# A change to a kernel

A Trainium2 kernel in Tile. Each change is traced through the code before it is run; then its result is given, and at the end why.

## The inputs

From the reference program:

~~~python
D_MODEL = 2048
BATCH = 1
SEQ = 512
DEPTH = 1
DEC_BATCH = 1
DEC_SEQ = 64
PAST_LEN = 256
CHUNK = 64
N_PAST_CHUNKS = 8
ATTN_WINDOW = N_PAST_CHUNKS * CHUNK
BAND = ATTN_WINDOW + CHUNK
D_ATTN = D_MODEL // 2
HEAD_DIM = 128
N_HEADS_A = D_ATTN // HEAD_DIM
D_GMLP = D_MODEL - D_ATTN
N_GROUPS_B = 8
GROUP_DIM_B = D_GMLP // N_GROUPS_B
GMLP_CHUNK = 128
REL_CLIP = 128
D_FF = ((8 * D_MODEL // 3 + 127) // 128) * 128
CONV_W = 3
D_IN = 3 * D_ATTN + 2 * D_GMLP
EPS = 1e-6
NEG_INF = -1e30
kernel_name = "hymba_chunk_attn_gmlp_convffn_step"
_drawn_inputs = setup_inputs
def setup_inputs(seed: int = 0) -> dict:
    key = jax.random.key(seed)
    ks = jax.random.split(key, 24)
    f = jnp.float32
    nrm = lambda i, shape, s: (jax.random.normal(ks[i], shape, f) * s)
    w_cache = min(ATTN_WINDOW, PAST_LEN)
    return {
        "x_prompt": nrm(0, (BATCH, SEQ, D_MODEL), 1.0),
        "x_sample": nrm(1, (DEC_BATCH, DEC_SEQ, D_MODEL), 1.0),
        "cache_attn_k": nrm(2, (DEPTH, DEC_BATCH, w_cache, N_HEADS_A, HEAD_DIM), 1.0),
        "cache_attn_v": nrm(3, (DEPTH, DEC_BATCH, w_cache, N_HEADS_A, HEAD_DIM), 1.0),
        "state_ffn_conv": nrm(4, (DEPTH, DEC_BATCH, CONV_W - 1, D_FF), 1.0),
        "norm_mix_g": 1.0 + nrm(5, (DEPTH, D_MODEL), 0.02),
        "w_in": nrm(6, (DEPTH, D_MODEL, D_IN), D_MODEL ** -0.5),
        "q_norm_g": 1.0 + nrm(7, (DEPTH, HEAD_DIM), 0.02),
        "k_norm_g": 1.0 + nrm(8, (DEPTH, HEAD_DIM), 0.02),
        "rel_bias_table": nrm(9, (DEPTH, N_HEADS_A, 2 * REL_CLIP + 1), 0.1),
        "gmlp_ln_g": 1.0 + nrm(10, (DEPTH, GROUP_DIM_B), 0.02),
        "gmlp_ln_b": nrm(11, (DEPTH, GROUP_DIM_B), 0.02),
        "gmlp_w_s": nrm(12, (DEPTH, N_GROUPS_B, GMLP_CHUNK, GMLP_CHUNK), GMLP_CHUNK ** -0.5),
        "gmlp_b_s": 1.0 + nrm(13, (DEPTH, N_GROUPS_B, GMLP_CHUNK), 0.02),
        "w_out": nrm(14, (DEPTH, D_MODEL, D_MODEL), D_MODEL ** -0.5),
        "norm_ffn_g": 1.0 + nrm(15, (DEPTH, D_MODEL), 0.02),
        "w_up": nrm(16, (DEPTH, D_MODEL, 2 * D_FF), D_MODEL ** -0.5),
        "ffn_conv_w": nrm(17, (DEPTH, CONV_W, D_FF), CONV_W ** -0.5),
        "ffn_conv_b": nrm(18, (DEPTH, D_FF), 0.02),
        "w_down": nrm(19, (DEPTH, D_FF, D_MODEL), D_FF ** -0.5),
    }
def setup_inputs(seed=0):
    import zlib
    import numpy as np
    out = dict(_drawn_inputs(seed))
    spreads = {}
    factors = {'q_norm_g': 8.0,
     'k_norm_g': 2.699,
     'rel_bias_table': 7.716,
     'gmlp_b_s': 6.009,
     'norm_ffn_g': 2.753,
     'ffn_conv_b': 5.901,
     'cache_attn_k': 8.0,
     'cache_attn_v': 8.0}
    for name, (base, spread) in spreads.items():
        noise = np.random.default_rng([zlib.crc32(name.encode()), seed]).standard_normal(out[name].shape)
        drawn = base * np.exp(spread * noise) if base else spread * noise
        out[name] = __import__('jax').numpy.asarray(drawn.astype(out[name].dtype))
    for name, factor in factors.items():
        out[name] = (out[name] * factor).astype(out[name].dtype)
    return out
~~~

## The kernel

This version passes the check below. Lines that stand in the diff are not repeated here, as marked.

~~~python
from contextlib import ExitStack
import concourse.bass as bass
import concourse.tile as tile
from concourse import mybir
from concourse.masks import make_identity
from concourse._compat import with_exitstack
F32 = mybir.dt.float32
F32R = mybir.dt.float32r
AF = mybir.ActivationFunctionType
ALU = mybir.AluOpType
AX = mybir.AxisListType
PSUM = bass.MemoryType.PSUM
P = 128
DM = 2048
KT = DM // P
SEQ = 512
NS = 64
T = SEQ + NS
HF = T // 2
NH = 8
NG = 8
DA = 1024
DFF = 5504
NF = DFF // P
CACHE = 256
# ... lines 26 to 32 stand in the diff
C_QG = C_GF + KT
C_KG = C_QG + 1
C_CW = C_KG + 1
C_CB = C_CW + 3 * NF
# ... lines 37 to 59 stand in the diff
    outp.append((ms, units_of(ms, k16, 6)))
    outp += [([("o", i)], units_of([("o", i)], k16, 8)) for i in range(3, KT)]
    ffn = []
    ups = []
    f0 = 0
    bounds = []
    for n in FFN_GROUPS:
        bounds.append((f0, f0 + n))
        f0 += n
    order = []
    for gi, (a, b) in enumerate(bounds):
        for j in range(a, b):
            order += [("a", j), ("g", j)]
            if j == a and gi > 0:
                order.append(("D", gi - 1))
    order.append(("D", len(bounds) - 1))
    i = 0
    while i < len(order):
        kind, j = order[i]
        if kind == "D":
            fk = list(range(*bounds[j]))
            m0 = 0
            if j == len(bounds) - 1:
                ms = [("d", m, j) for m in range(3)]
                ffn.append((ms, units_of(ms, fk, 6)))
                m0 = 3
            for m in range(m0, KT):
                ffn.append(([("d", m, j)], units_of([("d", m, j)], fk, 8)))
            i += 1
        elif i == 0:
            ms = order[:3]
            ffn.append((ms, units_of(ms, k16, 6)))
            i = 3
        else:
            ffn.append(([order[i]], units_of([order[i]], k16, 8)))
            i += 1
    return heads, gm, outp, ffn
COLBASE = {"q": 0, "k": DA, "v": 2 * DA, "u": 3 * DA, "b": 4 * DA}
@with_exitstack
def layer(ctx: ExitStack, tc: tile.TileContext, xT, wst, cst, strip, ckT, cv, gws, cstate,
          yT, kTo, vTo, convo, gvo):
    nc = tc.nc
    nc.scalar.preload_act_table_set("natural_log_exp_and_others")
    const = ctx.enter_context(tc.tile_pool(name="const", bufs=1))
# ... lines 104 to 113 stand in the diff
    ones_f = const.tile([P, P], F32, name="ones_f")
    ones = const.tile([P, P], F32R, name="ones")
    mhalf = const.tile([P, 8], F32, name="mhalf")
    qgs = const.tile([P, 1], F32, name="qgs")
    rx = const.tile([P, T], F32, name="rx")
    acc = const.tile([P, T], F32, name="acc")
    def col(c, n=1):
        return cs[:, c:c + n]
    def big(name):
        return tmpp.tile([P, 640], F32, tag="tmp", name=name)
    def small(name, n=8):
# ... lines 125 to 130 stand in the diff
    def load_split(n, name):
        raw = wpool.tile([P, 8 * P], F32, tag="raw", name=f"raw_{name}")
        hi = wpool.tile([P, 8 * P], F32R, tag="hi", name=f"hi_{name}")
        lo = wpool.tile([P, 8 * P], F32R, tag="lo", name=f"lo_{name}")
        w = n * P
        src = wst[woff[0]:woff[0] + P * w].rearrange("(p c) -> p c", p=P)
        woff[0] += P * w
        nc.sync.dma_start(raw[:, :w], src)
        nc.scalar.copy(hi[:, :w], raw[:, :w])
        nc.vector.tensor_tensor(lo[:, :w], raw[:, :w], f(hi[:, :w]), ALU.subtract)
# ... lines 141 to 155 stand in the diff
                first = m not in seen
                seen.add(m)
                fin = kt == last[m]
                for (w, x, st, sp) in ((wh, xh, first, False), (wh, xl, False, False),
                                       (wl, xh, False, fin)):
# ... lines 161 to 184 stand in the diff
        t = big(f"nw_{name}")[:, :T]
        nc.vector.tensor_tensor(t, y, y, ALU.mult)
        nc.vector.scalar_tensor_tensor(t, t, -0.5, a, ALU.mult, ALU.mult)
        nc.vector.scalar_tensor_tensor(y, t, 1.5, y, ALU.add, ALU.mult)
    def split(src, hi, lo):
        nc.scalar.copy(hi, src)
        nc.vector.tensor_tensor(lo, src, f(hi), ALU.subtract)
    XH, XL = [None] * KT, [None] * KT
# ... lines 193 to 202 stand in the diff
        nc.vector.scalar_tensor_tensor(XL[kt], x, col(C_GM + kt), f(XH[kt]),
                                       ALU.mult, ALU.subtract)
        add_squares(x, kt, "x")
    def add_squares(x, kt, name):
        if kt == 0:
            nc.scalar.activation(acc, x, AF.Square)
        else:
            sq = big(f"sq{name}_{kt}")[:, :T]
            nc.scalar.activation(sq, x, AF.Square)
            nc.gpsimd.tensor_tensor(acc, acc, sq, ALU.add)
    load_x(0)
    make_identity(nc, ident)
# ... lines 215 to 354 stand in the diff
        nc.sync.dma_start(gw, gws[g])
        ws = gw[:, :256].rearrange("p (a t) -> p a t", a=2)
        nc.gpsimd.affine_select(ws, ws, pattern=[[0, 2], [1, P]], compare_op=ALU.is_ge,
                                fill=0.0, base=0, channel_multiplier=-1)
# ... lines 359 to 372 stand in the diff
            bs = small(f"bs_{g}_{t}", 6)
            nc.vector.bn_stats(bs, vn[:, t, :])
            nc.vector.bn_aggr(mv[:, 2 * t:2 * t + 2], bs)
        nc.vector.tensor_scalar(rs[:, :5], mv[:, 1:10:2], EPS, None, ALU.add)
        nc.gpsimd.tensor_tensor(rs[:, :5], rs[:, :5], mhalf[:, :5], ALU.pow)
        for t in range(5):
            nc.vector.tensor_scalar(vn[:, t, :], vn[:, t, :], mv[:, 2 * t:2 * t + 1],
                                    rs[:, t:t + 1], ALU.subtract, ALU.mult)
        nc.vector.tensor_tensor(vn, vn, col(C_LG, P).unsqueeze(1).broadcast_to([P, 5, P]),
                                ALU.mult)
# ... lines 383 to 401 stand in the diff
        nc.scalar.activation(u, u, AF.Gelu)
        nc.vector.tensor_tensor(u, u, VS.pop(g), ALU.mult)
        ch = pC.tile([P, T], F32R, tag="C", name=f"gh_{g}")
# ... lines 405 to 414 stand in the diff
        nc.sync.dma_start(xr, xT[m])
        Y[m] = pA.tile([P, T], F32, tag="A", name=f"y_{m}")
        nc.vector.tensor_tensor(v2(Y[m]), half(ps), v2(xr), ALU.add)
        HH[m] = pA.tile([P, T], F32R, tag="A", name=f"hh_{m}")
        nc.scalar.activation(HH[m], Y[m], AF.Identity, scale=col(C_GF + m))
        add_squares(Y[m], m, "h")
    for grp in out_plan:
# ... lines 422 to 428 stand in the diff
    ACT = {}
    SILU = {}
    def up_a(j, ps):
        e = big(f"e_{j}")
        nc.gpsimd.memset(e[:, 0:2], 0.0)
        nc.gpsimd.tensor_copy(e[:, 514:516], convst[:, j, :])
        nc.vector.tensor_tensor(e[:, 2:2 + HF], ps[:, 0, :HF], rx[:, :HF], ALU.mult)
        nc.vector.tensor_tensor(e[:, 2 + HF:514], ps[:, 1, :SEQ - HF], rx[:, HF:SEQ], ALU.mult)
        nc.vector.tensor_tensor(e[:, 516:580], ps[:, 1, SEQ - HF:HF], rx[:, SEQ:], ALU.mult)
        nc.gpsimd.tensor_copy(conv_new[:, j, 0:2], e[:, 512:514])
        nc.gpsimd.tensor_copy(conv_new[:, j, 2:4], e[:, 578:580])
        t = big(f"cv_{j}")[:, :578]
        nc.vector.tensor_scalar(t, e[:, 0:578], col(C_CW + j), col(C_CB + j), ALU.mult, ALU.add)
        nc.vector.scalar_tensor_tensor(t, e[:, 1:579], col(C_CW + NF + j), t, ALU.mult, ALU.add)
        nc.vector.scalar_tensor_tensor(t, e[:, 2:580], col(C_CW + 2 * NF + j), t,
                                       ALU.mult, ALU.add)
        nc.scalar.activation(t, t, AF.Silu)
        SILU[j] = t
    def up_g(j, ps):
        g = big(f"g_{j}")[:, :T]
        nc.vector.tensor_tensor(v2(g), half(ps), v2(rx), ALU.mult)
        t = SILU.pop(j)
        nc.vector.tensor_tensor(g[:, :SEQ], g[:, :SEQ], t[:, :SEQ], ALU.mult)
        nc.vector.tensor_tensor(g[:, SEQ:], g[:, SEQ:], t[:, 514:578], ALU.mult)
        ch = pC.tile([P, T], F32R, tag="C", name=f"fh_{j}")
        cl = pC.tile([P, T], F32R, tag="C", name=f"fl_{j}")
        split(g, ch, cl)
        ACT[j] = (ch, cl)
    def down(m, gi, ps):
# ... lines 458 to 470 stand in the diff
            elif m[0] == "g":
                up_g(m[1], ps[m])
            else:
                down(m[1], m[2], ps[m])
    nc.sync.dma_start(convo, conv_new)
def kernel(x_prompt, x_sample, cache_attn_k, cache_attn_v, state_ffn_conv, norm_mix_g, w_in,
           q_norm_g, k_norm_g, rel_bias_table, gmlp_ln_g, gmlp_ln_b, gmlp_w_s, gmlp_b_s, w_out,
           norm_ffn_g, w_up, ffn_conv_w, ffn_conv_b, w_down):
    import numpy as np
    import concourse.bacc as bacc
    from concourse.bass_utils import run_bass_kernel_spmd
    def a(x):
        return np.asarray(x)
    xT = np.concatenate([a(x_prompt)[0], a(x_sample)[0]], axis=0).T.reshape(KT, P, T)
    wi = a(w_in)[0].reshape(KT, P, -1)
    wo = a(w_out)[0].reshape(KT, P, -1)
    wu = a(w_up)[0].reshape(KT, P, -1)
    wd = a(w_down)[0].reshape(NF, P, -1)
    def wtile(m, kt):
        kind, i = m[0], m[1]
        if kind == "o":
            w, c = wo, i * P
        elif kind == "a":
            w, c = wu, i * P
        elif kind == "g":
            w, c = wu, DFF + i * P
        elif kind == "d":
            w, c = wd, i * P
        else:
            w, c = wi, COLBASE[kind] + i * P
        return w[kt, :, c:c + P]
    parts = []
    for phase in plan():
        for ms, units in phase:
            for u in units:
                parts.append(np.concatenate([wtile(m, kt) for m, kt in u], axis=1).ravel())
    wst = np.concatenate(parts)
    cst = np.concatenate([
        a(norm_mix_g)[0].reshape(KT, P).T, a(norm_ffn_g)[0].reshape(KT, P).T,
        a(q_norm_g)[0][:, None], a(k_norm_g)[0][:, None],
        a(ffn_conv_w)[0].reshape(3 * NF, P).T, a(ffn_conv_b)[0].reshape(NF, P).T,
        np.tile(a(gmlp_ln_g)[0][None, :], (P, 1)), np.tile(a(gmlp_ln_b)[0][None, :], (P, 1)),
    ], axis=1)
    rel = 384 + np.arange(P)[:, None] - np.arange(512)[None, :]
    strip = a(rel_bias_table)[0][:, np.clip(rel, -128, 128) + 128]
    ckT = a(cache_attn_k)[0, 0].transpose(1, 2, 0)
    cv = a(cache_attn_v)[0, 0].reshape(2, P, NH, P).transpose(2, 1, 0, 3)
    wsT = a(gmlp_w_s)[0].transpose(0, 2, 1)
    gws = np.zeros((NG, P, 384), wsT.dtype)
    gws[:, :, :P] = wsT
    gws[:, 64:, P + 64:2 * P] = wsT[:, :64, :64]
    gws[:, :, 2 * P:] = a(gmlp_b_s)[0][:, None, :]
    cstate = a(state_ffn_conv)[0, 0].reshape(2, NF, P).transpose(2, 1, 0)
    ins = dict(xT=xT, wst=wst, cst=cst, strip=strip, ckT=ckT, cv=cv, gws=gws, cstate=cstate)
    outs = dict(yT=(KT, P, T), kTo=(NH, P, T), vTo=(NH, P, T), convo=(P, NF, 4), gvo=(NG, 64, P))
    nc = bacc.Bacc("TRN2", target_bir_lowering=False, num_devices=1)
    args, arrays = [], {}
    for n, x in ins.items():
        arrays[n] = np.ascontiguousarray(x)
        args.append(nc.dram_tensor(n, arrays[n].shape, mybir.dt.from_np(arrays[n].dtype),
                                   kind="ExternalInput").ap())
    for n, s in outs.items():
        args.append(nc.dram_tensor(n, s, F32, kind="ExternalOutput").ap())
    with tile.TileContext(nc) as tc:
        layer(tc, *args)
    r = run_bass_kernel_spmd(nc, [arrays], core_ids=[0]).results[0]
    y = np.asarray(r["yT"]).reshape(DM, T).T
    ko = np.asarray(r["kTo"]).transpose(2, 0, 1)
    vo = np.asarray(r["vTo"]).transpose(2, 0, 1)
    co = np.asarray(r["convo"]).transpose(2, 1, 0).reshape(4, DFF)
    go = np.asarray(r["gvo"]).transpose(1, 0, 2).reshape(NS, NG * P)
    def c(x):
        return np.ascontiguousarray(x)
    return (c(y[:SEQ])[None], c(y[SEQ:])[None],
            c(ko[:SEQ])[None, None], c(vo[:SEQ])[None, None], c(co[:2])[None, None],
            c(ko[SEQ:])[None, None], c(vo[SEQ:])[None, None], c(go)[None, None],
            c(co[2:])[None, None])
~~~

## The check

Each version is built for the chip and then run in the instruction-level simulator with its race detector on. The run must end, and the outputs must be finite and agree with the reference within bounds. A version can fail by a data race, a semaphore race, a deadlock, NaN or inf, wrong values, a read of memory that it has not written, or a refusal by the build. The simulator fills memory that was never written with NaN and refuses most reads of bytes that still belong to an earlier tile. Tile gives a tile its slot at its first write; tiles of one tag take their slots in the order in which the code first writes them, while other ready work may be reordered; a deadlock over slots is found when the kernel is built. The race detector takes semaphore waits and drains, with what follows from them, as order. Queue order serves between TensorE's matmuls and transposes, except in the row-tile case below; on another engine it does not order a compute instruction's write after an earlier compute instruction's read, whatever the distance. It also counts as data races, when nothing orders them, two engines on one PSUM bank and 32-partition quadrant, reads included; two matmuls from different row tiles of one tiling mode into one bank and quadrant; and two Pool instructions in which different Q7 cores both read or both write the same 16 partitions, the cores being counted from each operand's start partition. A wait on an engine's compute instruction covers its earlier compute instructions. Most reads of SBUF or PSUM bytes last written under another tensor's name are refused, padding included.

## Change 1, to the kernel above

~~~diff
--- before.py
+++ after.py
@@ -26,7 +26,14 @@
 EPS = 1e-6
 NEG = -1e30
 FFN_GROUPS = [7, 6, 6, 6, 6, 6, 6]
-TW = 580
+W_V = 3
+W_STAT = 7
+W_Q = 14
+W_Q0 = 12
+W_K = 8
+W_A = 3
+W_RX = 38
+W_LN = 16
 TOK0 = [0, 128, 256, 384, 448]
 C_GM = 0
 C_GF = C_GM + KT
@@ -37,23 +44,28 @@
 C_LG = C_CB + NF
 C_LB = C_LG + P
 C_N = C_LB + P
-def units_of(ms, kts, per):
+def units_of(ms, kts, per, head=()):
     flat = [(m, kt) for kt in kts for m in ms]
-    return [flat[i:i + per] for i in range(0, len(flat), per)]
+    out, i = [], 0
+    for n in head:
+        out.append(flat[i:i + n])
+        i += n
+    return out + [flat[j:j + per] for j in range(i, len(flat), per)]
 def plan():
     k16 = list(range(KT))
     heads = []
     for h in range(NH):
         ms = [("v", h), ("k", h), ("q", h)]
         if h == 0:
-            heads.append((ms, units_of(ms, k16, 6)))
+            ms = [("k", h), ("q", h), ("v", h)]
+            heads.append((ms, units_of(ms, k16, 6, (3, 3))))
         else:
             heads += [([m], units_of([m], k16, 8)) for m in ms]
     gm = []
-    seq = [("b", 0)]
-    for g in range(1, NG):
-        seq += [("b", g), ("u", g - 1)]
-    seq.append(("u", NG - 1))
+    seq = [("b", 0), ("b", 1), ("b", 2)]
+    for g in range(3, NG):
+        seq += [("u", g - 3), ("b", g)]
+    seq += [("u", NG - 3), ("u", NG - 2), ("u", NG - 1)]
     gm = [([m], units_of([m], k16, 8)) for m in seq]
     outp = []
     ms = [("o", i) for i in range(3)]
@@ -104,10 +116,12 @@
     wpool = ctx.enter_context(tc.tile_pool(name="wpool", bufs=3))
     pA = ctx.enter_context(tc.tile_pool(name="pA", bufs=2 * KT))
     pB = ctx.enter_context(tc.tile_pool(name="pB", bufs=2 * NH))
-    tmpp = ctx.enter_context(tc.tile_pool(name="tmpp", bufs=6))
-    pmain = ctx.enter_context(tc.tile_pool(name="pmain", bufs=3, space=PSUM))
+    tmpp = ctx.enter_context(tc.tile_pool(name="tmpp", bufs=7))
+    pmain = ctx.enter_context(tc.tile_pool(name="pmain", bufs=2, space=PSUM))
+    pflex = ctx.enter_context(tc.tile_pool(name="pflex", bufs=1, space=PSUM))
     pmisc = ctx.enter_context(tc.tile_pool(name="pmisc", bufs=2, space=PSUM))
     cs = const.tile([P, C_N], F32, name="cs")
+    nc.sync.dma_start(cs[:, :2 * KT], cst[:, :2 * KT])
     convst = const.tile([P, NF, 2], F32, name="convst")
     conv_new = const.tile([P, NF, 4], F32, name="conv_new")
     ident = const.tile([P, P], F32, name="ident")
@@ -125,6 +139,21 @@
         return tmpp.tile([P, n], F32, tag="small", name=name, bufs=12)
     def misc(name):
         return pmisc.tile([P, 512], F32, tag="misc", name=name)
+    def flex(name):
+        return pflex.tile([P, 2, 512], F32, tag="flex", name=name)
+    clock = [0]
+    pending = []
+    def spawn(gen, wait):
+        pending.append([clock[0] + wait, gen])
+    def tick():
+        clock[0] += 1
+        due = [p for p in pending if p[0] <= clock[0]]
+        if due:
+            p = min(due, key=lambda q: q[0])
+            try:
+                p[0] = clock[0] + next(p[1])
+            except StopIteration:
+                pending.remove(p)
     def f(ap):
         return ap.bitcast(F32)
     woff = [0]
@@ -141,15 +170,18 @@
         return hi, lo
     def products(group, operand, pre=None):
         ms, units = group
-        ps = {m: pmain.tile([P, 2, 512], F32, tag="main",
-                            name="ps_" + "_".join(str(i) for i in m)) for m in ms}
+        ps = {}
+        for i, m in enumerate(ms):
+            name = "ps_" + "_".join(str(c) for c in m)
+            ps[m] = (pmain.tile([P, 2, 512], F32, tag="main", name=name) if i < 2 else flex(name))
         last = {m: units and [kt for u in units for (mm, kt) in u if mm == m][-1] for m in ms}
         seen = set()
         for ui, u in enumerate(units):
+            if pre is not None:
+                for kt in sorted({kt for _, kt in u}):
+                    pre(kt)
             hi, lo = load_split(len(u), "_".join(str(i) for i in u[0][0]) + f"_{ui}")
             for ti, (m, kt) in enumerate(u):
-                if pre is not None:
-                    pre(kt)
                 xh, xl = operand(kt)
                 wh = hi[:, ti * P:(ti + 1) * P]
                 wl = lo[:, ti * P:(ti + 1) * P]
@@ -161,24 +193,22 @@
                     for j in range(2):
                         nc.tensor.matmul(ps[m][:, j, :HF], w, x[:, j * HF:(j + 1) * HF],
                                          start=st, stop=sp)
+                tick()
         return ps
     def v2(ap):
         return ap.rearrange("p (j c) -> p j c", j=2)
     def half(ps):
         return ps[:, :, :HF]
-    def colsum(src, name):
+    def parts(src, name):
         sh = tmpp.tile([P, 640], F32R, tag="tmp", name=f"sh_{name}")[:, :T]
         sl = tmpp.tile([P, 640], F32R, tag="tmp", name=f"sl_{name}")[:, :T]
-        nc.scalar.copy(sh, src)
-        nc.vector.tensor_tensor(sl, src, f(sh), ALU.subtract)
-        out = []
+        split(src, sh, sl)
+        return sh, sl
+    def colsum(sp, out):
         for j in range(2):
-            m = misc(f"cs{j}_{name}")
             c = slice(j * HF, (j + 1) * HF)
-            nc.tensor.matmul(m[:, :HF], ones, sh[:, c], start=True, stop=False)
-            nc.tensor.matmul(m[:, :HF], ones, sl[:, c], start=False, stop=True)
-            out.append(m[:, :HF])
-        return out
+            nc.tensor.matmul(out[j], ones, sp[0][:, c], start=True, stop=False)
+            nc.tensor.matmul(out[j], ones, sp[1][:, c], start=False, stop=True)
     def rsqrt(a, y, name):
         nc.scalar.activation(y, a, AF.Ln)
         nc.scalar.activation(y, y, AF.Exp, scale=-0.5)
@@ -193,10 +223,8 @@
     def load_x(kt):
         if XH[kt] is not None:
             return
-        x = big(f"x_{kt}")[:, :T]
+        x = pB.tile([P, T], F32, tag="B", name=f"x_{kt}")
         nc.sync.dma_start(x, xT[kt])
-        if kt == 0:
-            nc.gpsimd.dma_start(cs, cst)
         XH[kt] = pA.tile([P, T], F32R, tag="A", name=f"xh_{kt}")
         XL[kt] = pA.tile([P, T], F32R, tag="A", name=f"xl_{kt}")
         nc.scalar.activation(XH[kt], x, AF.Identity, scale=col(C_GM + kt))
@@ -215,140 +243,149 @@
     nc.gpsimd.memset(ones_f, 1.0)
     nc.vector.tensor_copy(ones, ones_f)
     nc.gpsimd.memset(mhalf, -0.5)
-    nc.gpsimd.dma_start(convst, cstate)
+    nc.sync.dma_start(cs[:, 2 * KT:], cst[:, 2 * KT:])
+    nc.sync.dma_start(convst, cstate)
     nc.vector.tensor_scalar(qgs, col(C_QG), P ** -0.5, None, ALU.mult)
     def rms_scale(dst, name, epsm=None):
+        sp = parts(acc, name)
+        yield 4
+        m = [misc(f"cs{j}_{name}") for j in range(2)]
+        colsum(sp, [x[:, :HF] for x in m])
         a = big(f"ms_{name}")[:, :T]
-        for j, m in enumerate(colsum(acc, name)):
-            nc.vector.tensor_scalar(a[:, j * HF:(j + 1) * HF], m, 1.0 / DM, EPS,
+        for j in range(2):
+            nc.vector.tensor_scalar(a[:, j * HF:(j + 1) * HF], m[j][:, :HF], 1.0 / DM, EPS,
                                     ALU.mult, ALU.add)
         if epsm is not None:
             nc.vector.tensor_scalar(epsm, a, EPS, None, ALU.mult)
         rsqrt(a, dst, name)
     heads_plan, gm_plan, out_plan, ffn_plan = plan()
-    heads_plan, gm_plan = list(heads_plan), list(gm_plan)
     def x_op(kt):
         return XH[kt], XL[kt]
     CAT = [None] * KT
-    with tc.tile_pool(name="pH", bufs=1) as pH:
+    def follow(gen):
+        spawn(gen, next(gen))
+    def flush():
+        while pending:
+            tick()
+    head_stack = ExitStack()
+    pH = head_stack.enter_context(tc.tile_pool(name="pH", bufs=1))
+    if True:
         epsm = pH.tile([P, T], F32, name="epsm")
-        def normed(ps, g, dst, name):
+        def normed(ps, g, name):
             raw = big(f"raw_{name}")[:, :T]
             nc.scalar.copy(v2(raw), half(ps))
             sq = big(f"sq_{name}")[:, :T]
             nc.scalar.activation(sq, raw, AF.Square)
-            a = big(f"a_{name}")[:, :T]
-            for j, m in enumerate(colsum(sq, name)):
-                c = slice(j * HF, (j + 1) * HF)
-                nc.vector.scalar_tensor_tensor(a[:, c], m, 1.0 / P, epsm[:, c],
-                                               ALU.mult, ALU.add)
-            rsqrt(a, sq, name)
-            nc.vector.scalar_tensor_tensor(dst, raw, g, sq, ALU.mult, ALU.mult)
+            sp = parts(sq, name)
+            yield W_STAT
+            m = flex(f"cs_{name}")
+            colsum(sp, [m[:, j, :HF] for j in range(2)])
+            nc.vector.scalar_tensor_tensor(v2(sq), half(m), 1.0 / P, v2(epsm),
+                                           ALU.mult, ALU.add)
+            y = big(f"rs_{name}")[:, :T]
+            rsqrt(sq, y, name)
+            nc.vector.scalar_tensor_tensor(raw, raw, g, y, ALU.mult, ALU.mult)
+            return raw
+        VN, KK, QQ = {}, {}, {}
         def v_post(h, ps):
             vt = big(f"vt_{h}")[:, :T]
             nc.vector.tensor_tensor(v2(vt), half(ps), v2(rx), ALU.mult)
             nc.sync.dma_start(vTo[h], vt)
             vn = pH.tile([P, 7, P], F32, tag="vn", name=f"vn_{h}", bufs=2)
+            VN[h] = vn
             nc.sync.dma_start(vn[:, 5:7, :], cv[h])
-            m = misc(f"vtr_{h}")
-            for t in range(4):
+            yield W_V
+            m = flex(f"vtr_{h}").rearrange("p j c -> p (j c)")
+            for t in range(5):
                 nc.tensor.transpose(m[:, t * P:(t + 1) * P], vt[:, TOK0[t]:TOK0[t] + P], ident)
-            nc.scalar.copy(vn[:, 0:4, :], m.rearrange("p (t d) -> p t d", t=4))
-            m = misc(f"vts_{h}")
-            nc.tensor.transpose(m[:, :P], vt[:, TOK0[4]:TOK0[4] + P], ident)
-            nc.scalar.copy(vn[:, 4, :], m[:, :P])
-            return vn
+            nc.scalar.copy(vn[:, 0:5, :].rearrange("p t d -> p (t d)"), m[:, :640])
         def k_post(h, ps):
-            kn = big(f"kn_{h}")[:, :T]
-            normed(ps, col(C_KG), kn, f"k{h}")
+            kn = yield from normed(ps, col(C_KG), f"k{h}")
             nc.sync.dma_start(kTo[h], kn)
+            yield W_K
             kh = pH.tile([P, T + CACHE], F32R, tag="kh", name=f"kh_{h}")
             kl = pH.tile([P, T + CACHE], F32R, tag="kl", name=f"kl_{h}")
             ck = pH.tile([P, CACHE], F32, tag="ck", name=f"ck_{h}")
             nc.sync.dma_start(ck, ckT[h])
+            split(kn, kh[:, :T], kl[:, :T])
             split(ck, kh[:, T:], kl[:, T:])
-            split(kn, kh[:, :T], kl[:, :T])
-            return kh, kl
+            KK[h] = (kh, kl)
         def q_post(h, ps):
-            qn = big(f"qn_{h}")[:, :T]
-            normed(ps, qgs, qn, f"q{h}")
+            qn = yield from normed(ps, qgs, f"q{h}")
             qh = pH.tile([P, T], F32R, tag="qh", name=f"qh_{h}")
             ql = pH.tile([P, T], F32R, tag="ql", name=f"ql_{h}")
             split(qn, qh, ql)
-            return qh, ql
-        def attend(h, vn, kh, kl, qh, ql):
+            QQ[h] = (qh, ql)
+            yield W_Q
+            yield from attend(h)
+        def attend(h):
+            vn, (kh, kl), (qh, ql) = VN.pop(h), KK.pop(h), QQ.pop(h)
             sb = pH.tile([P, 512], F32, tag="strip", name=f"strip_{h}", bufs=2)
             nc.sync.dma_start(sb, strip[h])
             nc.gpsimd.memset(sb[0:64, 448:512], NEG)
-            pt = pH.tile([P, 4, 512], F32, tag="pt", name=f"pt_{h}")
-            pts = pH.tile([P, 3, P], F32, tag="pts", name=f"pts_{h}")
-            def scores(t, k0, n, name):
+            pt = pH.tile([P, 13, P], F32, tag="pt", name=f"pt_{h}")
+            blk = [0, 1, 3, 6, 10]
+            S = {}
+            def scores(t):
+                name = f"{h}_{t}"
+                k0, n = (0, max(P * (t + 1), 256)) if t < 4 else (SEQ, NS + CACHE)
                 m = misc(f"sc_{name}")
                 q0 = TOK0[t]
                 for i, (a, b) in enumerate(((qh, kh), (qh, kl), (ql, kh))):
                     nc.tensor.matmul(m[:, :n], a[:, q0:q0 + P], b[:, k0:k0 + n],
                                      start=(i == 0), stop=(i == 2))
-                return m
-            def softmax(s, name):
+                s = pH.tile([P, 512], F32, tag="s", name=f"s_{name}", bufs=2)
+                S[t] = s
+                if t < 4:
+                    n = P * (t + 1)
+                    nc.vector.tensor_tensor(s[:, :n], m[:, :n], sb[:, 512 - n:], ALU.add)
+                    s = s[:, :n]
+                else:
+                    nc.gpsimd.memset(s[:, 0:64], 0.0)
+                    nc.vector.tensor_tensor(s[:, 64:128], m[:, 0:64], sb[:, 448:512], ALU.add)
+                    nc.vector.tensor_tensor(s[:, 128:384], m[:, 64:320], sb[:, 192:448], ALU.add)
+                    s = s[:, 64:384]
                 st = small(f"st_{name}")
                 nc.vector.tensor_reduce(st[:, 0:1], s, axis=AX.X, op=ALU.max, negate=True)
                 nc.scalar.activation(s, s, AF.Exp, bias=st[:, 0:1], accum_out=st[:, 1:2])
                 nc.vector.reciprocal(st[:, 2:3], st[:, 1:2])
                 nc.vector.tensor_scalar(s, s, st[:, 2:3], None, ALU.mult)
-            for t in range(4):
-                name = f"{h}_{t}"
-                n = P * (t + 1)
-                m = scores(t, 0, max(n, 256), name)
-                s = pH.tile([P, 512], F32, tag="s", name=f"s_{name}", bufs=2)
-                nc.vector.tensor_tensor(s[:, :n], m[:, :n], sb[:, 512 - n:], ALU.add)
-                softmax(s[:, :n], name)
-                m = misc(f"ptr_{name}")
-                for j in range(t + 1):
+            def turn(t):
+                s = S.pop(t)
+                m = misc(f"ptr_{h}_{t}")
+                n = t + 1 if t < 4 else 3
+                for j in range(n):
                     nc.tensor.transpose(m[:, j * P:(j + 1) * P], s[:, j * P:(j + 1) * P], ident)
-                nc.scalar.copy(pt[:, 0:t + 1, t * P:(t + 1) * P],
-                               m[:, :n].rearrange("p (j c) -> p j c", c=P))
-            name = f"{h}_s"
-            m = scores(4, SEQ, NS + CACHE, name)
-            s = pH.tile([P, 512], F32, tag="s", name=f"s_{name}", bufs=2)
-            nc.gpsimd.memset(s[:, 0:64], 0.0)
-            nc.vector.tensor_tensor(s[:, 64:128], m[:, 0:64], sb[:, 448:512], ALU.add)
-            nc.vector.tensor_tensor(s[:, 128:384], m[:, 64:320], sb[:, 192:448], ALU.add)
-            softmax(s[:, 64:384], name)
-            m = misc(f"ptr_{name}")
-            for j in range(3):
-                nc.tensor.transpose(m[:, j * P:(j + 1) * P], s[:, j * P:(j + 1) * P], ident)
-            nc.scalar.copy(pts, m[:, :384].rearrange("p (j c) -> p j c", c=P))
+                nc.scalar.copy(pt[:, blk[t]:blk[t] + n, :].rearrange("p j c -> p (j c)"),
+                               m[:, :n * P])
+            for step in ((scores, 0), (scores, 4), (turn, 0), (scores, 1), (turn, 4), (scores, 2),
+                         (turn, 1), (scores, 3), (turn, 2), None, (turn, 3), None):
+                if step is not None:
+                    step[0](step[1])
+                yield W_A
             ch = pB.tile([P, T], F32R, tag="B", name=f"ch_{h}")
             cl = pB.tile([P, T], F32R, tag="B", name=f"cl_{h}")
             CAT[h] = (ch, cl)
-            m = misc(f"pvs_{h}")
-            for i in range(3):
-                nc.tensor.matmul(m[:, :P], vn[:, 4 + i, :], pts[:, i, :],
-                                 start=(i == 0), stop=(i == 2))
-            split(m[:, 64:P], ch[:, SEQ:], cl[:, SEQ:])
-            m = misc(f"pv_{h}")
-            for i in range(4):
-                nc.tensor.matmul(m[:, i * P:], vn[:, i, :], pt[:, i, i * P:],
-                                 start=(i == 0), stop=(i == 3))
-            split(m, ch[:, :SEQ], cl[:, :SEQ])
-        pre = load_x
-        for h in range(NH):
-            ps = {}
-            if h == 0:
-                ps.update(products(heads_plan.pop(0), x_op, pre))
-                rms_scale(rx, "x", epsm)
-            if h > 0:
-                ps.update(products(heads_plan.pop(0), x_op))
-            vn = v_post(h, ps[("v", h)])
-            if h > 0:
-                ps.update(products(heads_plan.pop(0), x_op))
-            kh, kl = k_post(h, ps[("k", h)])
-            if h > 0:
-                ps.update(products(heads_plan.pop(0), x_op))
-            qh, ql = q_post(h, ps[("q", h)])
-            attend(h, vn, kh, kl, qh, ql)
-        assert not heads_plan
-    pC = ctx.enter_context(tc.tile_pool(name="pC", bufs=2 * NG + 1))
+            m = flex(f"pv_{h}")
+            for t in range(5):
+                n = t + 1 if t < 4 else 3
+                out = m[:, 0, t * P:(t + 1) * P] if t < 4 else m[:, 1, :P]
+                for j in range(n):
+                    nc.tensor.matmul(out, vn[:, j if t < 4 else 4 + j, :], pt[:, blk[t] + j, :],
+                                     start=(j == 0), stop=(j == n - 1))
+            split(m[:, 0, :], ch[:, :SEQ], cl[:, :SEQ])
+            split(m[:, 1, 64:P], ch[:, SEQ:], cl[:, SEQ:])
+        spawn(rms_scale(rx, "x", epsm), W_RX)
+        first = True
+        for grp in heads_plan:
+            ps = products(grp, x_op, load_x if first else None)
+            first = False
+            for m in grp[0]:
+                gen = {"v": v_post, "k": k_post, "q": q_post}[m[0]](m[1], ps[m])
+                if len(grp[0]) > 1 and m[0] == "q":
+                    spawn(gen, W_Q0)
+                else:
+                    follow(gen)
     VS = {}
     def gate_v(g, ps):
         gw = big(f"gw_{g}")[:, :384]
@@ -359,14 +396,12 @@
         gv = big(f"gv_{g}")[:, :T]
         nc.vector.tensor_tensor(v2(gv), half(ps), v2(rx), ALU.mult)
         nc.scalar.activation(gv, gv, AF.Gelu)
+        yield W_V
         vn = big(f"gn_{g}").rearrange("p (t c) -> p t c", c=P)
-        m = misc(f"gtr_{g}")
-        for t in range(4):
+        m = flex(f"gtr_{g}").rearrange("p j c -> p (j c)")
+        for t in range(5):
             nc.tensor.transpose(m[:, t * P:(t + 1) * P], gv[:, TOK0[t]:TOK0[t] + P], ident)
-        nc.scalar.copy(vn[:, 0:4, :], m.rearrange("p (t d) -> p t d", t=4))
-        m = misc(f"gts_{g}")
-        nc.tensor.transpose(m[:, :P], gv[:, TOK0[4]:TOK0[4] + P], ident)
-        nc.scalar.copy(vn[:, 4, :], m[:, :P])
+        nc.scalar.copy(vn.rearrange("p t c -> p (t c)"), m[:, :640])
         mv = small(f"mv_{g}", 16)
         rs = small(f"rs_{g}")
         for t in range(5):
@@ -383,19 +418,19 @@
         nc.vector.tensor_tensor(vn, vn, col(C_LB, P).unsqueeze(1).broadcast_to([P, 5, P]),
                                 ALU.add)
         nc.sync.dma_start(gvo[g], vn[64:P, 4, :])
+        yield W_LN
         vs = big(f"vs_{g}")[:, :T]
         VS[g] = vs
-        m = misc(f"sg_{g}")
+        m = flex(f"sg_{g}")
         for t in range(4):
-            nc.tensor.matmul(m[:, t * P:(t + 1) * P], vn[:, t, :], gw[:, :P],
+            nc.tensor.matmul(m[:, 0, t * P:(t + 1) * P], vn[:, t, :], gw[:, :P],
                              start=True, stop=True)
+        nc.tensor.matmul(m[:, 1, :P], vn[:, 4, :], gw[:, P:2 * P], start=True, stop=True)
         bsp = gw[:, 256:384]
         nc.vector.tensor_tensor(vs[:, :SEQ].rearrange("p (t c) -> p t c", t=4),
-                                m.rearrange("p (t c) -> p t c", t=4),
+                                m[:, 0, :].rearrange("p (t c) -> p t c", t=4),
                                 bsp.unsqueeze(1).broadcast_to([P, 4, P]), ALU.add)
-        m = misc(f"sgs_{g}")
-        nc.tensor.matmul(m[:, :P], vn[:, 4, :], gw[:, P:2 * P], start=True, stop=True)
-        nc.vector.tensor_tensor(vs[:, SEQ:], m[:, 64:P], bsp[:, :64], ALU.add)
+        nc.vector.tensor_tensor(vs[:, SEQ:], m[:, 1, 64:P], bsp[:, :64], ALU.add)
     def gate_u(g, ps):
         u = big(f"u_{g}")[:, :T]
         nc.vector.tensor_tensor(v2(u), half(ps), v2(rx), ALU.mult)
@@ -405,10 +440,18 @@
         cl = pC.tile([P, T], F32R, tag="C", name=f"gl_{g}")
         split(u, ch, cl)
         CAT[NH + g] = (ch, cl)
-    for grp in gm_plan:
+    pC = None
+    for i, grp in enumerate(gm_plan):
         (kind, g), = grp[0]
         ps = products(grp, x_op)[(kind, g)]
-        (gate_v if kind == "b" else gate_u)(g, ps)
+        if i == 2:
+            flush()
+            head_stack.close()
+            pC = ctx.enter_context(tc.tile_pool(name="pC", bufs=2 * NG + 1))
+        if kind == "b":
+            follow(gate_v(g, ps))
+        else:
+            gate_u(g, ps)
     HH, HL, Y = [None] * KT, [None] * KT, [None] * KT
     def out_post(m, ps):
         xr = big(f"xr_{m}")[:, :T]
@@ -422,7 +465,9 @@
         ps = products(grp, lambda kt: CAT[kt])
         for m in grp[0]:
             out_post(m[1], ps[m])
-    for m in range(KT):
+    def load_hl(m):
+        if HL[m] is not None:
+            return
         HL[m] = pB.tile([P, T], F32R, tag="B", name=f"hl_{m}")
         nc.vector.scalar_tensor_tensor(HL[m], Y[m], col(C_GF + m), f(HH[m]),
                                        ALU.mult, ALU.subtract)
@@ -458,13 +503,11 @@
         nc.vector.tensor_tensor(v2(Y[m]), half(ps), v2(Y[m]), ALU.add)
         if gi == len(FFN_GROUPS) - 1:
             nc.sync.dma_start(yT[m], Y[m])
-    scaled = False
-    for grp in ffn_plan:
+    spawn(rms_scale(rx, "h"), 6)
+    for i, grp in enumerate(ffn_plan):
         kind = grp[0][0][0]
-        ps = products(grp, (lambda kt: ACT[kt]) if kind == "d" else (lambda kt: (HH[kt], HL[kt])))
-        if not scaled:
-            rms_scale(rx, "h")
-            scaled = True
+        ps = products(grp, (lambda kt: ACT[kt]) if kind == "d" else (lambda kt: (HH[kt], HL[kt])),
+                      load_hl if i == 0 else None)
         for m in grp[0]:
             if m[0] == "a":
                 up_a(m[1], ps[m])
~~~

### Trace

1. The diff, hunk by hunk.
- Constants: `W_*` yield delays replace `TW`.
- `units_of`/`plan`: head 0 becomes k, q, v, two units of 3 tiles first; the gMLP order becomes b0, b1, b2, u0, b3, ...
- Pools: `tmpp` bufs 7, `pmain` 2, new `pflex` 1; `cs` loaded in two sync DMAs.
- `flex`, `spawn`, `tick`: a trace-time scheduler of generators.
- `products`: the third member of a group goes to `flex`; `pre` moves ahead of `load_split`; one `tick()` per weight tile.
- `parts`/`colsum` are split; `colsum` writes into caller tiles.
- `load_x`: `x` moves to tag B.
- Head block: generators; `normed` in place; `pt` becomes [P,13,P]; `vtr`, `cs`, `pv` use `flex`.
- `gate_v`: two yields, `flex`; `pH` closed and `pC` opened at `i == 2`.
- `load_hl` becomes a `pre`; `rms_scale(rx, "h")` is spawned.

2. PSUM space: `pmain` 2×2 banks, `pflex` 2, `pmisc` 2, total 8 banks. It fits exactly.

3. Clock. Group 0 covers ticks 1–48, each later group 16. One generator step runs per tick, the one with the smallest due time. `rms_scale` x starts at tick 38; units end at tiles 3, 6, 12, ..., 36, 42, 48. Tick 38 lies in the unit of tiles 37–42, whose `kt` values are 12 and 13 (flat indices 36–41, `kt` = index // 3). `pre(kt)` has therefore run only for `kt` ≤ 13.

4. Is `acc` complete when `sp = parts(acc, name)` is traced at tick 38? The unit split is checked first: `head=(3, 3)` gives flat 0–2 and 3–5, then units of 6 from index 6: 6–11, ..., 36–41, 42–47. `load_x(14)` and `load_x(15)` are called by `pre` at the start of the unit 42–47, after tick 42. `add_squares(x, kt, "x")` sits in `load_x`. The printed early return `if XH[kt] is not None: return` and the single `load_x(0)` preload nothing further. So `split(acc, sh, sl)` is traced before `nc.gpsimd.tensor_tensor(acc, acc, sq, ALU.add)` for `kt` 14 and 15. Tile orders by trace order: those adds wait on the read as write-after-read. The sum holds 14 of the 16 feature tiles.

5. Size of the error. `yield 4` resumes at tick 42: `colsum(sp, ...)` uses the parts taken at tick 38, `a = m/DM + EPS`, `rsqrt(a, dst)`. With unit-variance `x`, `a` ≈ 14/16, so `rx` is high by √(16/14) ≈ 1.069. `vt = half(ps) * rx` goes straight to `vTo[h]`, so every V output is about 7% high; `gv` and `u` carry the same factor. q and k see it only through `epsm`, which is negligible. The values are finite and wrong on every schedule, provided the build and run end.

6. `rms_scale(rx, "h")`: spawned after the `out_plan` loop, so `acc` holds all 16 `add_squares(Y[m], m, "h")`. It writes `rx` about 10 ticks into the first FFN group of 48 tiles, ahead of `up_a`. Any leftovers in `pending`? The last `gate_v(7)` is followed by u5, u6, u7, so it finishes before that. This one is sound.

7. Flex slot in group 0. `ps_v_0` holds the single slot until `v_post(0)` reads it in its first segment, traced at clock 48. `rms_scale` uses `misc`. `cs_k0` is first written at tick 55, after that read. Later flex tiles (`vtr`, `cs`, `pv`, `gtr`, `sg`) are written and read within one segment. In the out and FFN three-member groups, the reader follows `products`, and `rms_scale` h uses `misc`. No cycle arises here.

8. Main slots. `ps_q_0` is read when `q_post(0)` starts at tick 60. v1 (ticks 49–64) takes the slot of `ps_k_0`, read at 48; k1 starts at 65, after the read at 60. Two slots suffice.

9. Do `KK`, `VN`, `QQ` exist at `attend`? Head 0: k resumes at 55, writes `kh_0` at 63; q at 60, 67, `attend(0)` at 81. Twelve yields of 3 put `pv_0` near 117. Head 1: v1 post 64, k1 post 80, 87, `kh_1` at 95; q1 post 96, `qh_1` at 103, `attend(1)` at 117.
`kh` has one slot: the last read of `kh_0` is `(scores, 3)`, step 7, at 81 + 21 = 102. But `kh_1` is first written at tick 95, before it in trace order.

10. Does that deadlock? `split(kn, kh_1, kl_1)` needs the slot, released after `scores(3)` of head 0. These are distinct tiles, and other ready work may be reordered, so the split can be held until the release. What `scores(3)` needs: a `misc` slot, an `s` slot (bufs 2) and a `small` slot. `s` order is 0, 4, 1, 2, 3, with turn(0), turn(4), turn(1) ahead of each reuse. None depends on `kh_1`. The held split keeps `raw_k1` in `tmp`; with 7 slots, the live tiles near 96 are `raw_k1`, `raw_q1`, `sq_q1`, `sh`, `sl`, then `rs_q1`, `nw_q1`: 7, with `sh`, `sl` released after `colsum`. `qh_1` at 103 follows `scores(3)`. For head 2: `attend(1)` at about 117 reaches `scores(3)` near 138–140, and `kh_2` comes at 128 + 15 = 143, after it. Only head 0 shows the inversion, and no cycle appears.

11. `vn` (bufs 2): `vn_2` is first written by DMA at 112, and `vn_0` is last read by `pv_0` near 117. `vtr_2` is written into flex at 115, and its reader `nc.scalar.copy(vn[:, 0:5, :]...)` needs the `vn_2` slot. That slot needs `pv_0` done, and `pv_0` needs the flex slot, first written after `vtr_2` in tag order. Ticks are checked exactly: `attend(0)` steps fall at 81, 84, 87, ...; at 87 k1 (due 87) ties, and `min` takes the earlier entry in `pending`, q0, so k1 slips to 88. Steps continue 90, ..., 114 (step 11), then `pv_0` at 117. `v_post(2)` is followed at clock 112 and resumes at 115, untied. So `vtr_2` (115) precedes `pv_0` (117) in tag flex.

12. The cycle: `pv_0` waits for the release of `vtr_2`; that release waits for the copy into `vn_2`; `vn_2` waits for a free `vn` slot. `vn_1` is held until `pv_1`, later still in flex order, and `vn_0` until `pv_0`. Both slots depend on flex tiles behind `vtr_2`. The q0 timing holds: spawned at 48 + 12 = 60, `W_STAT` to 67, `W_Q` to 81, with no other step due at those ticks (51, 55, 63 are distinct; v1 is due at 67 but later in `pending`). No printed line breaks the cycle.

13. Remaining places. `vtr` block 4 lands at columns 512–639, the second bank, and no transpose crosses a bank. `pv` groups in bank 0 run one after another, each finished before the next `start`. `blk` gives 1+2+3+4+3 = 13 blocks. Tag B: the 16 `x` tiles release early, `ch`/`cl` fill 16 slots, and `hl` follows the out phase. `cs` column ranges are both loaded before their readers. The SBUF total cannot be formed from the printed lines; `pH` shrinks by 2 KiB + 1 KiB of `pt`/`pts` at most while `tmpp` grows 2560 bytes.

14. Weighing. The wrong `rx` of steps 4–5 is certain but shows only at the output comparison. The slot cycle of steps 11–12 between `vtr_2`, `vn_2` and `pv_0` follows from trace order alone and is found at build time, so it is met first. The forecast is a deadlock, with wrong values as the fallback.

Verdict before the run: it deadlocks (chance of passing: 4 in 100).

### Result

The version was refused by the build.

~~~text
ValueError: Not enough space for pool "pC" with 38.25 kb per partition, max_allocated=0 in MemoryType.SB. There was 36.6875 kb per partition left
  Pool allocated at kernel.py:450
  line 578, in kernel: layer(tc, *args)
~~~

## Trying a fix

The message refuses pool "pC": 17 slots of 576 fp32 take 38.25 kb, while 36.6875 kb are left. `bufs=7` on `tmpp` took another 2.5 kb, more than the shortfall of 1.5625 kb. A repair must free that much. `2 * NG` slots, 36 kb, suffice: gMLP holds 16 tiles, and FFN holds at most 14 of its first group plus `fh_7`, `fl_7` before `("D", 0)`. This keeps the seventh `tmpp` slot. The refusal comes during tracing and hides two faults of the trace. Steps 11 and 12's cycle needs `pv_0` ahead of `vtr_2` at 115; `W_Q0 = 8` supplies that. Steps 4 and 5's incomplete `acc` needs a start after tick 42 and `rx` before `v_post(0)` at 48; `W_RX = 43` does both.

~~~diff
--- before.py
+++ after.py
@@ -30,8 +30,8 @@
 W_STAT = 7
 W_Q = 14
-W_Q0 = 12
+W_Q0 = 8
 W_K = 8
 W_A = 3
-W_RX = 38
+W_RX = 43
 W_LN = 16
 TOK0 = [0, 128, 256, 384, 448]
@@ -448,5 +448,5 @@
             flush()
             head_stack.close()
-            pC = ctx.enter_context(tc.tile_pool(name="pC", bufs=2 * NG + 1))
+            pC = ctx.enter_context(tc.tile_pool(name="pC", bufs=2 * NG))
         if kind == "b":
             follow(gate_v(g, ps))
~~~

Pool `pC` then fits with 0.6875 kb over. `q_post(0)` starts at 56, after `cs_k0` at 55; `attend(0)` starts at 78 and `pv_0` is traced at 114, one tick before `vtr_2`. Later heads keep a wider margin. `rx` is written at 47 from all 16 tiles. The `tmp` tiles stay within seven by count. The inversion of `kh_1` before `(scores, 3)` remains, without a cycle; it and the narrow margin are the main risks. Chance of passing: 80 in 100.

The patched version passed the check.

The run confirms that 16 slots of `pC` fit and serve both phases; the patched version was not run on a chip. The patch cures the overflow. It gives up the spare seventeenth slot. `bufs=6` on `tmpp` is another place to mend, by the byte count. It is the patch's cure, not the cycle of steps 11 and 12, that needs `pv_0` ahead of `vtr_2`; the cycle arises when `vtr_2` is written first. `W_Q0 = 8` and `W_RX = 43` rest on the recount; no run tested either alone.

## Why change 1 failed

A pool takes, for each tag, its slots times the bytes of its largest tile on each partition from the point where it opens, next to every pool still open. The Trainium skill, "SBUF — State Buffer", gives about 208 KiB usable per partition. `head_stack.close()` has by then released `pH`, so its savings do not count. Before the change, six `tmp` slots left 960 bytes spare beside seventeen slots.

On a chip. The build refuses this version, so no program exists and nothing reaches a chip.

The trace in hindsight. Step 13 went wrong: "The SBUF total cannot be formed from the printed lines". The `bufs` and tile shapes of the pools open beside `pC` were printed: they sum, with `pC` and before padding, to 214372 bytes per partition, over about 208 KiB. The step set the growth of `tmpp` against savings in `pH`, without checking that `pH` is closed first. Step 14 therefore ranked a deadlock first.

Step 3's "each later group 16" holds for the other head groups and the gMLP groups, but not for all groups: the first output and FFN groups have 48 tiles, and the `d` groups have 6, 7 or 18.

Step 9 puts `kh_1` at tick 95; after the tie at 87 and another at 96 it is 97. The same step puts `attend(1)` at 117; q0 wins the tie there with `pv_0`, so it starts at 118.

The faults of steps 4–5 and 11–12 recount correctly, but no run showed them: the refusal came first, and the patched version changes both delays along with the pool.

To carry over. When a change makes a pool larger, by more slots, larger tiles or new tags, add up the SBUF bytes where that pool opens and wherever a later pool opens beside it, counting only the pools open there; savings in a pool already closed offset nothing.
